# A change to a kernel

A Trainium2 kernel in Tile. Each change is traced through the code before it is run; then its result is given, and at the end why.

## The inputs

From the reference program:

~~~python
D_MODEL = 1024
BATCH = 1
SEQ = 1024
DEPTH = 1
MEM_LEN = 256
N_MIXERS = 4
GROUP_WIDTH = D_MODEL // N_MIXERS
DIL_HEADS = 4
DIL_HEAD_DIM = GROUP_WIDTH // DIL_HEADS
DIL_BRANCHES = ((128, 1), (512, 4), (2048, 16))
ATTN_BLOCK = 128
RET_HEADS = 4
RET_DK = GROUP_WIDTH // RET_HEADS
RET_DV = GROUP_WIDTH // RET_HEADS
RET_CHUNK = 128
GLA_HEADS = 4
GLA_DV = GROUP_WIDTH // GLA_HEADS
GLA_DK = GLA_DV // 2
GLA_GATE_RANK = 16
GLA_TAU = 16.0
GLA_CHUNK = 64
S5_CH = 16
S5_GROUPS = GROUP_WIDTH // S5_CH
S5_STATE = 64
S5_DT_MIN = 1e-3
S5_DT_MAX = 1e-1
MEM_HEADS = 4
MEM_HEAD_DIM = D_MODEL // MEM_HEADS
D_FF = (8 * D_MODEL + 767) // 768 * 256
DEEPNORM_ALPHA = (2 * DEPTH) ** 0.25
DEEPNORM_BETA = (8 * DEPTH) ** -0.25
LN_EPS = 1e-5
NEG_INF = -1e30
D_IN = sum(IN_SIZES)
kernel_name = 'hybrid_dilated_ret_gla_s5_block'
_first_inputs = setup_inputs
_narrow_inputs = setup_inputs
~~~

The reference program's inputs, by name, type and shape:

~~~text
x: float32 [1, 1024, 1024]
mem: float32 [1, 256, 1024]
w_in: float32 [1, 1024, 2832]
ret_gn_g: float32 [1, 256]
gla_w_gate: float32 [1, 16, 128]
gla_b_gate: float32 [1, 128]
gla_gn_g: float32 [1, 256]
s5_a_re: float32 [1, 16, 64]
s5_a_im: float32 [1, 16, 64]
s5_log_dt: float32 [1, 16]
s5_b_re: float32 [1, 16, 64, 16]
s5_b_im: float32 [1, 16, 64, 16]
s5_c_re: float32 [1, 16, 16, 64]
s5_c_im: float32 [1, 16, 16, 64]
s5_d: float32 [1, 16, 16]
s5_w_glu: float32 [1, 256, 256]
s5_b_glu: float32 [1, 256]
w_mix_out: float32 [1, 1024, 1024]
ln_mix_g: float32 [1, 1024]
ln_mix_b: float32 [1, 1024]
w_mem_q: float32 [1, 1024, 1024]
w_mem_kv: float32 [1, 1024, 2048]
w_mem_o: float32 [1, 1024, 1024]
ln_mem_g: float32 [1, 1024]
ln_mem_b: float32 [1, 1024]
w_ff_gate: float32 [1, 1024, 2816]
w_ff_up: float32 [1, 1024, 2816]
w_ff_down: float32 [1, 2816, 1024]
ln_ff_g: float32 [1, 1024]
ln_ff_b: float32 [1, 1024]
~~~

## The kernel

This version passes the check below. Parts that the changes do not touch are left out, as marked.

~~~python
import math
from contextlib import ExitStack
import numpy as np
import concourse.bass as bass
import concourse.tile as tile
from concourse import mybir
F32 = mybir.dt.float32
F32R = mybir.dt.float32r
I32 = mybir.dt.int32
U8 = mybir.dt.uint8
BF16 = mybir.dt.bfloat16
AF = mybir.ActivationFunctionType
# ... lines 13 to 17 left out
D = 1024
KC = D // P
DFF = 2816
NFF = DFF // P
ALPHA = 2.0 ** 0.25
EPS = 1e-5
WCH = 1024
C4 = 37
NPAIR = NFF // 2
NST = NPAIR - 2
NFIRST = 3
# ... lines 29 to 31 left out
class Kernel:
    def __init__(self, ctx, tc, a):
        self.tc, self.nc, self.a, self.es = tc, tc.nc, a, ctx
        self.c4 = ctx.enter_context(tc.tile_pool(name="c4", bufs=C4))
        self.cst = ctx.enter_context(tc.tile_pool(name="cst", bufs=1))
        self.sp = ctx.enter_context(tc.tile_pool(name="sp", bufs=4))
        self.wp = ctx.enter_context(tc.tile_pool(name="wp", bufs=1))
        self.psx = ctx.enter_context(ExitStack())
        self.ps = self.psx.enter_context(tc.tile_pool(name="ps", bufs=2, space=PSUM))
        dr = ctx.enter_context(tc.tile_pool(name="ydr", bufs=1, space=bass.MemoryType.DRAM))
# ... lines 42 to 45 left out
        self.hdr = [{q: dt(f"h{q}{i}", 512) for q in (HV if i < NST else HC)} for i in range(NPAIR)]
        self.tdr = [{q: dt(f"t{q}{i}", 512) for q in ("T1", "T2", "T3", "T4")} for i in range(NST)]
# ... lines 48 to 72 left out
    def next_w(self, ahead=3):
        while self.wq and len(self.wi) <= ahead:
            self.wi.append(self.loadw(*self.wq.pop(0)))
        return self.wi.pop(0)
    def item(self, name, gen, srcs):
        self.items.append((name, gen, srcs))
# ... lines 79 to 90 left out
    def weave(self, mixer, limit, rate=1.0):
        at = {it[0]: i for i, it in enumerate(self.items)}
# ... lines 93 to 113 left out
    def big(self, s, dt=F32):
        t = self.c4.tile([P, 1024], dt, tag="c4", name=self.nm(s))
        i = self.nc.gpsimd.memset(t[:, 0:2].bitcast(F32), 0.0)
        if self.touch is not None:
            self.order(i, self.touch)
        self.touch = i
        return t
# ... lines 121 to 124 left out
    def split(self, hi, lo, src):
        return (self.nc.scalar.copy(out=hi, in_=src),
                self.nc.vector.tensor_tensor(out=lo, in0=src, in1=hi.bitcast(F32), op=ALU.subtract))
    def split_all(self, parts):
        for hi, lo, src in parts:
            self.nc.scalar.copy(out=hi, in_=src)
        for hi, lo, src in parts:
            self.last = self.nc.vector.tensor_tensor(out=lo, in0=src, in1=hi.bitcast(F32), op=ALU.subtract)
    def loadw(self, src, n=1024):
        raw = self.wp.tile([P, WCH], F32, tag="wraw", name=self.nm("wraw"), bufs=3)
        load = self.nc.sync.dma_start(raw[:, :n], src)
        hi = self.wp.tile([P, WCH], F32R, tag="whi", name=self.nm("whi"), bufs=4)
        lo = self.wp.tile([P, WCH], F32R, tag="wlo", name=self.nm("wlo"), bufs=4)
        self.last_load = (load, *self.split(hi[:, :n], lo[:, :n], raw[:, :n]))
# ... lines 139 to 207 left out
    def last_norm(self, tt, g, b, out):
# ... lines 209 to 218 left out
        nc.vector.tensor_scalar(out=t, in0=m, scalar1=c, scalar2=None, op0=ALU.subtract)
# ... lines 220 to 244 left out
    def new_xT(self, s, ks=range(4)):
        return [{k: self.big(s, F32R) for k in ks} for _ in range(2)]
# ... lines 247 to 249 left out
    def mem_load(self):
        m = [[], []]
        for i in range(2):
            raw = self.wp.tile([P, WCH], F32, tag="wraw", name=self.nm("wraw"), bufs=3)
            self.gate(self.nc.sync.dma_start(raw[:, :1024], self.a["memT"][i]), self.last)
            hi, lo = self.big("memh", F32R), self.big("meml", F32R)
            self.split(hi, lo, raw[:, :1024])
            m[0].append(hi)
            m[1].append(lo)
        self.memT = m
    def fill_kv(self):
        m = self.memT
        mem = lambda k: [m[i][k // 4][:, (k % 4) * 256:(k % 4) * 256 + 256] for i in range(2)]
        self.KT = [[self.big("KT", F32R) for _ in range(2)] for _ in range(2)]
# ... lines 264 to 272 left out
        self.V = [[self.big("V", F32R) for _ in range(2)] for _ in range(2)]
        for cg in range(2):
            w = [self.next_w() for _ in range(4)]
# ... lines 276 to 284 left out
    def load_y(self, k):
        raw = self.big("yraw")
        self.gate(self.nc.sync.dma_start(raw, self.ydr[k]), self.late)
        return raw
    def mix_pre(self, hf, anchor):
        raw = [self.big("yraw") for _ in range(2)]
        for k in range(4, 8):
            self.gate(self.nc.sync.dma_start(raw[k // 2 - 2][:, (k % 2) * 512:(k % 2) * 512 + 512],
                                             self.ydr[k][:, hf * 512:(hf + 1) * 512]), anchor)
        self.yT.append(self.new_xT("yT", (2, 3)))
        for k in range(2):
            self.split(self.yT[hf][0][2 + k], self.yT[hf][1][2 + k], raw[k])
# ... lines 297 to 312 left out
    def fill_mixcd(self):
        self.X = []
        for tt in range(NT):
            self.X.append(self.big("X"))
            self.gate(self.nc.sync.dma_start(self.X[tt], self.a["x"][tt]), self.last)
        for c in range(2):
            w = [self.next_w() for _ in range(2)]
            for tt in range(NT):
                yield from self.mix_part(tt, c, w, range(4, 8), ALPHA, False)
    def fill_mixab(self):
        g, b = self.bcast_row("ln_mix_g"), self.bcast_row("ln_mix_b")
        w = [self.next_w() for _ in range(4)]
        self.x1T = [None, None]
        self.mark = None
        for tt in range(NT):
            if tt % 4 == 0:
                hf = tt // 4
                self.yT[hf] = [{**d, **e} for d, e in zip(self.yT[hf], self.new_xT("yT", (0, 1)))]
# ... lines 331 to 345 left out
    def fill_q(self, hf, h):
        xT = self.x1T[hf]
        q = self.t[f"q{hf}{h}"] = [self.big("q", F32R) for _ in range(2)]
# ... lines 349 to 357 left out
    def mem_scores(self, q, h):
        nc = self.nc
        pp = [self.bank("s").rearrange("p (t m) -> p t m", t=2) for _ in range(2)]
# ... lines 361 to 378 left out
    def mem_turn(self, pm):
        pT = [self.big("pT", F32R) for _ in range(2)]
        ps = [self.tr("pt") for _ in range(2)]
# ... lines 382 to 388 left out
    def mem_pv(self, pT, h):
        o = [self.big("oT", F32R) for _ in range(2)]
        ps = self.two("pv")
        ps = [ps[:, :512], ps[:, 512:]]
        for dt in range(2):
            for mt in range(2):
                c = h * 256 + dt * P
                self.mm3(ps[dt], [self.V[i][mt][:, c:c + P] for i in range(2)],
                         [x[:, mt * 512:(mt + 1) * 512] for x in pT], mt == 0, mt == 1)
        self.split_all([[x[:, dt * 512:(dt + 1) * 512] for x in o] + [ps[dt]] for dt in range(2)])
        return o
    def mem_heads(self, hf):
        pm, o = {}, []
        if hf:
            yield "o0"
        yield f"q{hf}0"
        yield f"q{hf}1"
        def scores(h):
            pm[h] = self.mem_scores(self.t.pop(f"q{hf}{h}"), h)
        scores(0)
        yield 6.0
        pT = self.mem_turn(pm.pop(0))
        yield 2.2
        o.append(self.mem_pv(pT, 0))
        yield f"q{hf}2"
        scores(1)
        yield 6.2
        pT = self.mem_turn(pm.pop(1))
        scores(2)
        yield 0.5
        o.append(self.mem_pv(pT, 1))
        yield 2.5
        pT = self.mem_turn(pm.pop(2))
        yield f"q{hf}3"
        o.append(self.mem_pv(pT, 2))
        self.xt_new(1 - hf)
        t0 = 0 if hf else 4
        self.xt(t0)
        oT = self.t[f"o{hf}"] = [[x[i] for x in o] for i in range(2)]
        w, ps = [self.next_w() for _ in range(4)], self.two("wo")
        self.o_part(ps, oT, w, 0, range(2))
        scores(3)
        self.o_part(ps, oT, w, 0, range(2, 6))
        self.o_part(ps, oT, w, 1, range(3))
        pT = self.mem_turn(pm.pop(3))
        self.o_part(ps, oT, w, 1, range(3, 6))
        o.append(self.mem_pv(pT, 3))
        for i in range(2):
            oT[i].append(o[3][i])
        self.ow = w, ps
        self.xt(t0 + 1)
    def xt_new(self, hf):
        if hf:
            self.x1T[1] = self.new_xT("xT")
        else:
            self.xr, self.xv = {}, {}
    def xt(self, t):
        if self.xr is None:
            self.transpose_x(self.X[t], self.x1T[t // 4], t)
        else:
            self.x2_turn(t)
    def x2_turn(self, t):
        th, c0 = t // 4, (t % 4) * P
        for kh in range(2):
            if t % 4 == 0:
                self.xr[kh, th] = [self.big("xr") for _ in range(2)]
            ps = self.tr("xt")
            for k in range(4):
                kk = 4 * kh + k
                self.tp(ps[:, k, :], self.X[t][:, kk * P:(kk + 1) * P])
            for kp in range(2):
                (self.nc.scalar.copy if t >= 6 else self.copy)(self.xr[kh, th][kp].rearrange("p (k t) -> p k t", k=2)[:, :, c0:c0 + P],
                                                                ps[:, 2 * kp:2 * kp + 2, :])
            if t == 3:
                self.x2_version(f"B{kh + 1}1", self.xr[kh, 0])
    def x2_version(self, name, src):
        v = self.xv[name] = [[self.big("xv", F32R) for _ in range(2)] for _ in range(2)]
        for kp in range(2):
            self.split(v[0][kp], v[1][kp], src[kp])
    def x2_sums(self):
        tt = lambda e, o, a, b, op: [e.tensor_tensor(out=o[i], in0=a[i], in1=b[i], op=op) for i in range(2)]
        v, g = self.nc.vector, self.nc.gpsimd
        b11, b12, b21, b22 = [self.xr[q] for q in ((0, 0), (0, 1), (1, 0), (1, 1))]
# ... lines 472 to 484 stand in the diff
            lhs = [oT[i][k // 2][:, (k % 2) * 512 + t * P:(k % 2) * 512 + t * P + P] for i in range(2)]
            r = [x[:, (k % 2) * 512:(k % 2) * 512 + 512] for x in w[k // 2]]
            self.mm3(ps[:, t * 512:(t + 1) * 512], lhs, r, k == 0, k == KC - 1)
    def fill_o(self, hf):
        oT = self.t[f"o{hf}"]
        if hf == 0:
            self.lnm = self.bcast_row("ln_mem_g"), self.bcast_row("ln_mem_b")
        w, pair = self.ow
        for c in range(2):
            if c:
                w = [self.next_w() for _ in range(4)]
            for t in range(4) if c else (2, 0, 3):
                tt = 4 * hf + t
                if t == 0 and not c:
                    for i in range(2):
                        self.o_part(pair, oT, w, i, range(6, KC))
                    for i in range(2):
                        self.residual(self.X[tt + i], slice(0, 512), 0, pair[:, i * 512:(i + 1) * 512], ALPHA)
                    yield 2.6
                    self.xt(2 if hf else 6)
                    yield 0.9
                    continue
                ps = self.bank("wo")
                for k in range(KC):
                    lhs = [oT[i][k // 2][:, (k % 2) * 512 + t * P:(k % 2) * 512 + t * P + P] for i in range(2)]
                    r = [x[:, (k % 2) * 512:(k % 2) * 512 + 512] for x in w[k // 2]]
                    self.mm3(ps, lhs, r, k == 0, k == KC - 1)
                    if k == KC - 1:
                        self.residual(self.X[tt], slice(c * 512, (c + 1) * 512), c, ps, ALPHA)
                        if c:
                            self.layer_norm(self.X[tt], *self.lnm, 2)
                            self.nc.sync.dma_start(self.xdr[tt], self.X[tt])
                    yield 0.65
                if not c and t == 3:
                    self.xt(3 if hf else 7)
                    yield 0.9
                if c and hf and t >= 2:
                    self.xt(tt - 2)
                    yield 0.9
    def memory(self):
        a = self.a
        self.xr = None
        wo = [a["w_o"][c, p] for c in range(2) for p in range(4)]
        self.items, self.fi = [], 0
        for hf in range(2):
            if hf:
                self.item("o0", self.fill_o(0), wo)
            for h in range(4):
                self.item(f"q{hf}{h}", self.fill_q(hf, h), [a["w_q"][2 * h + f] for f in range(2)])
        self.item("o1", self.fill_o(1), wo)
        self.weave(self.mem_heads(0), "q03")
        self.weave(self.mem_heads(1), "q13")
# ... lines 537 to 550 stand in the diff
        for c, raw in zip((0, 512), raws) if len(raws) > 1 else ((0, raws[0]),):
            n = raw.shape[-1]
            self.split(hi[:, c:c + n], lo[:, c:c + n], raw)
        return hi, lo
    def gu_stream(self):
        nc, g = self.nc, self.nc.gpsimd
        wt = lambda: self.wp.tile([P, WCH], F32, tag="wraw", name=self.nm("wraw"), bufs=3)
        def load(t, i, q):
            nc.sync.dma_start(t, self.a["w_gu"][i, q])
            return t
        def sub(o, x, y, op=ALU.subtract):
            g.tensor_tensor(out=o, in0=x, in1=y, op=op)
# ... lines 563 to 583 stand in the diff
    def more_v(self, n):
        while len(self.vi) < n:
            v = next(self.vs, None)
            if v is None:
                break
            self.vi.append(v)
    def next_v(self, ahead=2):
        self.more_v(ahead + 1)
        return self.vi.pop(0)
    def gu_prod(self, ps, name, start):
        w, x = self.next_v(), self.xv[name]
        for m in range(2):
            for k in range(4):
                c = m * 512 + k * P
# ... lines 598 to 605 stand in the diff
        if mid:
            mid()
        for m in self.gu_prod(c, "B21", False):
            if m:
                nc.vector.tensor_tensor(out=h, in0=h, in1=c[1], op=ALU.mult)
            else:
                nc.scalar.activation(out=h, in_=c[0], func=AF.Silu)
        return e1, h
# ... lines 614 to 620 stand in the diff
            tt(v, H(t, m), src[m], H(t, m))
            if m == 0:
                nc.scalar.activation(out=H(t, 0), in_=H(t, 0), func=AF.Silu)
            else:
                tt(v, H(t, 0), H(t, 0), H(t, 1), ALU.mult)
        for m in self.gu_prod(b, "T1", True):
            tt(v, H(q, m), b[m], H(e1, m))
        for m in self.gu_prod(a, "T2", True):
            tt(v, H(u, m), a[m], H(e1, m))
        for m in self.gu_prod(b, "B22", False):
            finish(u, m, b)
        for m in self.gu_prod(a, "T3", False):
            finish(q, m, a)
        a11, a21, a22, a12 = h, H(u, 0), H(q, 0), H(e1, 0)
        d = self.hdr[i]
        st = lambda n, t: nc.sync.dma_start(d[n], t)
        st("A11", a11)
        st("A22", a22)
        if i < NST:
            s1, s2, s3, s4 = H(q, 1), self.half("s2"), H(u, 1), H(e1, 1)
            tt(g, s1, a21, a22)
            st("S1", s1)
            tt(g, s2, s1, a11, ALU.subtract)
            st("S2", s2)
            tt(g, s3, a11, a21, ALU.subtract)
            st("S3", s3)
        else:
            st("A21", a21)
        for m in self.gu_prod(a, "T4", False):
            finish(e1, m, a)
        st("A12", a12)
        if i < NST:
            tt(g, s4, a12, s2, ALU.subtract)
            st("S4", s4)
    def down_stream(self):
        nc = self.nc
        wd = self.a["w_down"]
        for an, bn in self.DOWN:
            for i in range(NST):
                r = self.wp.tile([P, WCH], F32, tag="wraw", name=self.nm("wraw"), bufs=3)
                nc.sync.dma_start(r[:, :512], self.hdr[i][an])
                b = self.tdr[i][bn] if bn[0] == "T" else wd[i + (bn[1] == "2") * NPAIR][
                    :, (bn[2] == "2") * 512:(bn[2] == "2") * 512 + 512]
                nc.sync.dma_start(r[:, 512:], b)
                yield self.versions(r)
# ... lines 666 to 689 stand in the diff
            self.X.append(self.big("X"))
            nc.sync.dma_start(self.X[t], self.xdr[t])
        g, b = self.bcast_row("ln_ff_g"), self.bcast_row("ln_ff_b")
        self.vs = self.down_stream()
        hs = [slice(0, 512), slice(512, 1024)]
        def product(ps, start, evict):
            for i in range(NST):
                w = self.next_v()
                for j in range(4):
                    self.mm3(ps[j], [q[:, j * P:(j + 1) * P] for q in w], [q[:, 512:] for q in w],
                             start and i == 0, i == NST - 1, skip_group_check=True)
                    if i == NST - 1:
                        x, sl, scale = evict(j)
                        nc.vector.scalar_tensor_tensor(out=x[:, sl], in0=x[:, sl], scalar=scale, in1=ps[j],
                                                       op0=ALU.mult, op1=ALU.add)
        L = []
        def last(i, f, q):
            hv, wv = [[self.big("dv", F32R) for _ in range(2)] for _ in range(2)]
            raw = [self.big("dr") for _ in range(2)]
            for t in range(2):
                nc.sync.dma_start(raw[0][:, hs[t]], self.hdr[i][f"A{t + 1}{q}"])
            nc.sync.dma_start(raw[1], self.a["w_down"][f])
            self.split(*hv, raw[0])
            self.split(*wv, raw[1])
            L.append((hv, wv))
        X = self.X
        r = [self.bank("dr") for _ in range(4)]
        product(r, True, lambda j: (X[4 + j], hs[1], ALPHA))
        ac = [self.bank("da") for _ in range(4)]
        product(ac, True, lambda j: (X[j], hs[0], ALPHA))
        last(NST, NST, 1)
        product(ac, False, lambda j: (X[j], hs[1], ALPHA))
        last(NST, NST + NPAIR, 2)
        product(r, False, lambda j: (X[j], hs[1], 1.0))
        last(NST + 1, NST + 1, 1)
        product(ac, False, lambda j: (X[4 + j], hs[1], 1.0))
        last(NST + 1, NST + 1 + NPAIR, 2)
        product(ac, False, lambda j: (X[4 + j], hs[0], ALPHA))
        r = [self.bank("dr") for _ in range(4)]
        product(r, True, lambda j: (X[j], hs[0], 1.0))
        for tt in range(NT):
            for nh in range(2):
                ps = self.bank("dn")
                for i, (hv, wv) in enumerate(L):
                    self.mm3(ps, [x[:, tt * P:(tt + 1) * P] for x in hv], [x[:, hs[nh]] for x in wv],
                             i == 0, i == len(L) - 1)
                self.residual(X[tt], hs[nh], nh, ps, 1.0)
            self.last_norm(tt, g, b, out)
    def load_xk(self, k, eng):
        nc = self.nc
        raw = self.big("xraw")
        self.xh[k], self.xl[k] = self.big("xh", F32R), self.big("xl", F32R)
        for hf in range(2):
            sl = slice(hf * 512, (hf + 1) * 512)
            i = (eng.dma_start(raw[:, sl], self.a["xT"][k][:, sl]), nc.scalar.copy(out=self.xh[k][:, sl], in_=raw[:, sl]),
                 (nc.vector if k < 2 else nc.gpsimd).tensor_tensor(
                     out=self.xl[k][:, sl], in0=raw[:, sl], in1=self.xh[k][:, sl].bitcast(F32), op=ALU.subtract))
            if k < 2:
                self.chain(i)
                if hf == 0:
                    self.w0.append(self.next_w(0))
                    self.chain(self.last_load)
    def chain(self, ins):
        if self.prev is not None:
            for i, e in zip(ins, self.prev):
                self.order(i, e)
        self.prev = ins
    def xm(self, k, sl):
        return [self.xh[k][:, sl], self.xl[k][:, sl]]
    def proj_first(self):
        self.xh, self.xl = [None] * KC, [None] * KC
        self.prev, self.w0 = None, []
        self.pinned = True
        acc = [self.two("p0"), self.two("p0"), [self.bank("p0"), self.bank("p0")]]
        acc = [[a[:, :512], a[:, 512:]] for a in acc[:2]] + acc[2:]
        warm = self.tr("warm").rearrange("p a b -> p (a b)")
        for _ in range(4):
            self.mm(warm[:, :256], self.zero[:, :P], self.zero[:, :256], start=True, stop=True)
        w0 = self.a["w_p0"]
        self.wq += [(w0[0][:, :384], 384), (w0[0][:, 384:], 384)] + [(w0[kp], 768) for kp in range(1, 4)]
# ... lines 770 to 788 left out
        for f in range(2):
# ... lines 790 to 793 left out
            self.su.append(t)
            self.nc.sync.dma_start(self.sur[f][:, 3 * P:], t)
        t = self.big("gq")
# ... lines 797 to 799 left out
    def ev_q(self, name):
        t = [None, None]
        self.t[name] = t
        def evac(hf, ps):
            if hf == 0:
                t[:] = [self.big("q", F32R) for _ in range(2)]
# ... lines 806 to 840 left out
    def fill_v(self, name, n):
        c = 4 if n == 256 else 3
        w = [self.next_w() for _ in range(-(-KC // c))]
        out = []
        for tt in range(NT):
            if tt % 4 == 0:
                out.append(self.big(name))
# ... lines 848 to 867 left out
    def dilated(self, f):
# ... lines 869 to 872 left out
        for h in range(2):
            z = self.big("Z")
            nc.sync.dma_start(z, self.a["dil_bias"][2 * f + h])
            Z.append(z)
        pb, tb = [self.big("dp") for _ in range(2)], [self.big("dpT") for _ in range(3)]
# ... lines 878 to 968 left out
    def head_norm(self, x, v, scale=None):
# ... lines 970 to 972 left out
        g4 = lambda q: q.rearrange("p (t h) -> p t h", h=4)
        s4 = lambda q: q.unsqueeze(1).to_broadcast([P, 4, 4])
        if scale is not None:
            nc.vector.tensor_tensor(out=g4(v), in0=g4(v), in1=s4(scale[1]), op=ALU.mult)
        nc.vector.tensor_scalar(out=v, in0=v, scalar1=1.0 / 64, scalar2=EPS, op0=ALU.mult, op1=ALU.add)
        rs = self.rsqrt(v, 16, "hn")
        if scale is not None:
            nc.vector.tensor_tensor(out=g4(rs), in0=g4(rs), in1=s4(scale[0]), op=ALU.mult)
# ... lines 981 to 991 left out
    def retention(self):
# ... lines 993 to 1000 left out
        kdt = [self.big("kdt") for _ in range(2)]
# ... lines 1002 to 1012 left out
        for tt in range(NT - 1):
# ... lines 1014 to 1021 left out
        for tt in range(NT - 1):
# ... lines 1023 to 1033 left out
        y = [self.big("yb") for _ in range(2)]
# ... lines 1035 to 1066 left out
        for tt in range(NT):
# ... lines 1068 to 1082 left out
    def gla(self):
# ... lines 1084 to 1086 left out
        q = self.big("gq")
# ... lines 1088 to 1097 left out
        for i in range(2):
# ... lines 1099 to 1106 left out
            anchor = nc.vector.tensor_tensor(out=la[:, sl], in0=la[:, sl], in1=z, op=ALU.subtract)
# ... lines 1108 to 1112 left out
        qi, ke, kd = [self.big("qi") for _ in range(2)], None, la
# ... lines 1114 to 1127 left out
        nc.vector.tensor_tensor(out=la.rearrange("p (c n) -> p c n", n=64), in0=bl.to_broadcast([P, 16, 64]),
                                in1=b3, op=ALU.subtract)
# ... lines 1130 to 1159 left out
        y = [self.big("yc") for _ in range(2)]
# ... lines 1161 to 1163 left out
        def scores(tt):
            sl = slice(tt * P, (tt + 1) * P)
            s = self.two("gs").rearrange("p (a n) -> p a n", a=2)
# ... lines 1167 to 1193 left out
        for tt in range(NT):
# ... lines 1195 to 1207 left out
    def exp_precise(self, x, n, s):
# ... lines 1209 to 1215 left out
        v.tensor_scalar(out=k, in0=k, scalar1=M, scalar2=None, op0=ALU.subtract)
# ... lines 1217 to 1226 left out
    def sincos(self, ph, m, fh, fl, sn, cs, anchor=None):
# ... lines 1228 to 1231 left out
        v.tensor_scalar(out=sn, in0=ph, scalar1=M, scalar2=M, op0=ALU.add, op1=ALU.subtract)
        v.tensor_tensor(out=ph, in0=ph, in1=sn, op=ALU.subtract)
        v.tensor_tensor(out=sn, in0=fl, in1=m, op=ALU.mult)
        v.tensor_tensor(out=ph, in0=ph, in1=sn, op=ALU.add)
        v.tensor_scalar(out=sn, in0=ph, scalar1=M, scalar2=M, op0=ALU.add, op1=ALU.subtract)
        v.tensor_tensor(out=ph, in0=ph, in1=sn, op=ALU.subtract)
# ... lines 1238 to 1240 left out
    def s5_setup(self):
# ... lines 1242 to 1250 left out
        are, aim, dt = self.s5a[:, 0:8], self.s5a[:, 8:16], t("dt", 8)
# ... lines 1252 to 1257 left out
        v.tensor_scalar(out=k, in0=k, scalar1=M, scalar2=None, op0=ALU.subtract)
# ... lines 1259 to 1266 left out
        v.tensor_scalar(out=fh, in0=fh, scalar1=3072.0, scalar2=None, op0=ALU.subtract)
        v.tensor_tensor(out=fl, in0=f, in1=fh, op=ALU.subtract)
# ... lines 1269 to 1295 left out
        v.tensor_tensor(out=fi, in0=fi, in1=x, op=ALU.subtract)
# ... lines 1297 to 1303 left out
        v.tensor_tensor(out=bb[0], in0=bb[0], in1=y, op=ALU.subtract)
# ... lines 1305 to 1317 left out
    def s5_powers(self, src, t0, j0, neg, s, eng):
# ... lines 1319 to 1322 left out
        for i in range(2):
# ... lines 1324 to 1332 left out
            for g in range(2):
                r = slice(64 * g, 64 * g + 64)
                o = w4[r, :, :, 16 * g:16 * g + 16]
                if i == 0:
                    v.tensor_tensor(out=o, in0=a4[r], in1=b4[r], op=ALU.subtract)
                elif neg:
                    v.scalar_tensor_tensor(out=o, in0=a4[r], scalar=-1.0, in1=b4[r], op0=ALU.mult, op1=ALU.subtract)
                else:
                    v.tensor_tensor(out=o, in0=a4[r], in1=b4[r], op=ALU.add)
            out.append(w)
        return out
    def s5_tables(self, h):
# ... lines 1345 to 1349 left out
        for i in range(2):
# ... lines 1351 to 1358 left out
            Vw.append(o)
# ... lines 1360 to 1371 left out
        self.s5t.append((Vw, K.rearrange("p (b a c) -> p a b c", a=4, b=2), Cp))
# ... lines 1373 to 1386 left out
    def s5_scan(self, h, Vw, D, rot):
# ... lines 1388 to 1397 left out
        z, zz, s, xs = [self.big("s5z") for _ in range(4)]
        zr, zi, ta, tb = r3(z[:, :512]), r3(z[:, 512:]), r3(zz[:, :512]), r3(zz[:, 512:])
        tt = lambda o, a, b, op: v.tensor_tensor(out=o, in0=a, in1=b, op=op)
# ... lines 1401 to 1411 left out
        tt(zi, zi, tb, ALU.subtract)
# ... lines 1413 to 1420 left out
        tt(xr[:, :, hi], ta[:, :, lo], tb[:, :, lo], ALU.subtract)
# ... lines 1422 to 1438 left out
        tt = lambda o, a, b, op: v.tensor_tensor(out=o, in0=a, in1=b, op=op)
# ... lines 1440 to 1455 left out
    def s5_glu(self, D):
        nc, v, g2 = self.nc, self.nc.vector, self.su
        y = D[0:2]
        for f in range(2):
            gq = D[2 + f]
            v.tensor_scalar(out=gq, in0=g2[f], scalar1=0.25, scalar2=None, op0=ALU.mult)
# ... lines 1462 to 1466 left out
            for tq in range(2):
# ... lines 1468 to 1470 left out
                v.scalar_tensor_tensor(out=y[f].rearrange("p (c t) -> p t c", t=8)[:, 4 * tq:4 * tq + 4, :],
                                       in0=th.rearrange("p (t c) -> p t c", c=P), scalar=1.0,
                                       in1=gq[:, sl].rearrange("p (t c) -> p t c", c=P), op0=ALU.add, op1=ALU.mult)
        self.spill(6, y)
    def s5_start(self):
        nc = self.nc
        W = [self.s5_powers(self.s5["bb"], 0, 4 * h, False, [self.big("s5W") for _ in range(2)], nc.vector)
             for h in range(2)]
        C = [self.s5_powers(self.s5["c"], 8, 4 * h, True, [self.big("s5C") for _ in range(2)], nc.gpsimd)
             for h in range(2)]
        self.s5w, self.s5t = list(zip(W, C)), []
        self.s5r = self.s5_rot(0)
        self.s5D = [self.big("s5D") for _ in range(4)]
        self.s5d3 = [d.rearrange("p (s c) -> p s c", c=P) for d in self.s5D]
    def s5_run(self):
        D = self.s5d3
# ... lines 1487 to 1538 left out
    def spill(self, k, y):
        for i, t in enumerate(y):
# ... lines 1541 to 1600 left out
def host(i):
# ... lines 1602 to 1619 left out
    f["w_gu"] = np.stack([np.stack([np.concatenate([chunks_k(w, t * P, P, range(4 * q, 4 * q + 4)) for w in gu], axis=1)
                                    for t in (p, p + NPAIR) for q in range(2)]) for p in range(NPAIR)])
    f["w_down"] = np.asarray(i["w_ff_down"])[0].reshape(NFF, P, D)
# ... lines 1623 to 1627 left out
    o = dict(dq=0, dk=256, dv=512, rq=768, rk=1024, rv=1280, rg=1536, gq=1792, gk=1920, gv=2048, glow=2304,
             gog=2320, su=2576)
    o["su0"], o["su1"] = o["su"], o["su"] + P
    w0 = np.concatenate([w[:, o[n]:o[n] + P] for n in ("su0", "su1", "gq")], axis=1)
# ... lines 1632 to 1641 left out
    are, aim, ldt, br, bi, cr, ci = [np.asarray(i["s5_" + n])[0] for n in
                                     ("a_re", "a_im", "log_dt", "b_re", "b_im", "c_re", "c_im")]
# ... lines 1644 to 1662 left out
~~~

## The check

Each version is built for the chip and then run in the instruction-level simulator with its race detector on. The run must end, and the outputs must be finite and agree with the reference within bounds. A version can fail by a data race, a semaphore race, a deadlock, NaN or inf, wrong values, a read of memory that it has not written, or a refusal by the build. The simulator fills memory that was never written with NaN and refuses most reads of bytes that still belong to an earlier tile. Tile gives a tile its slot at its first write; tiles of one tag take their slots in the order in which the code first writes them, while other ready work may be reordered; a deadlock over slots is found when the kernel is built.

## Change 1, to the kernel above

~~~diff
--- before.py
+++ after.py
@@ -472,13 +472,13 @@
         tt(v, b11, b12, b11, ALU.subtract)
         self.x2_version("T1", b11)
         tt(v, b11, b22, b11, ALU.subtract)
-        self.x2_version("T2", b11)
         self.qu = [self.big(n) for n in ("gq", "gu2")]
         tt(g, b12, b22, b12, ALU.subtract)
+        tt(g, self.qu, b21, b11, ALU.subtract)
+        self.x2_version("T2", b11)
         self.x2_version("B22", b22)
-        tt(g, b21, b21, b11, ALU.subtract)
         self.x2_version("T3", b12)
-        self.x2_version("T4", b21)
+        self.x2_version("T4", self.qu)
         self.xr = None
     def o_part(self, ps, oT, w, t, ks):
         for k in ks:
@@ -537,14 +537,16 @@
         while self.fill(len(self.items) - 1) is not None:
             pass
     def down_sums(self, i):
-        nc = self.nc
-        raw = [self.big("dw") for _ in range(2)]
-        for r, f in zip(raw, (i, i + NPAIR)):
-            nc.sync.dma_start(r, self.a["w_down"][f])
-        (b11, b12), (b21, b22) = [(q[:, :512], q[:, 512:]) for q in raw]
-        for n, o, x, y in (("T1", b11, b12, b11), ("T3", b12, b22, b12), ("T2", b22, b22, b11), ("T4", b21, b21, b22)):
-            nc.gpsimd.tensor_tensor(out=o, in0=x, in1=y, op=ALU.subtract)
-            nc.sync.dma_start(self.tdr[i][n], o)
+        nc, raw = self.nc, self.dw
+        b11, b12, b21, b22 = [raw[:, q * 256:(q + 1) * 256] for q in range(4)]
+        for c in (0, 256):
+            for r, f in enumerate((i, i + NPAIR)):
+                nc.sync.dma_start(raw[:, r * 512:(r + 1) * 512].rearrange("p (q c) -> p q c", q=2),
+                                  self.a["w_down"][f].rearrange("p (q c) -> p q c", q=2)[:, :, c:c + 256])
+            for n, o, x, y in (("T1", b11, b12, b11), ("T3", b12, b22, b12), ("T2", b22, b22, b11),
+                               ("T4", b21, b21, b22)):
+                nc.gpsimd.tensor_tensor(out=o, in0=x, in1=y, op=ALU.subtract)
+                nc.sync.dma_start(self.tdr[i][n][:, c:c + 256], o)
     def versions(self, *raws):
         hi = self.wp.tile([P, WCH], F32R, tag="whi", name=self.nm("whi"), bufs=4)
         lo = self.wp.tile([P, WCH], F32R, tag="wlo", name=self.nm("wlo"), bufs=4)
@@ -563,21 +565,22 @@
         for i in range(NFIRST):
             for q in range(2):
                 yield self.versions(load(wt(), i, q))
+        r21, r22, s1, s2 = self.g4
         for i in range(NPAIR):
             r11 = load(wt(), i, 0)
             if i >= NFIRST:
                 yield self.versions(r11)
             r12 = load(wt(), i, 1)
-            t = self.g0 if i == 0 else [self.big(n) for n in ("gr", "gr", "gs", "gs")]
-            r21, r22, s1, s2 = load(t[0], i, 2), load(t[1], i, 3), t[2], t[3]
+            load(r21, i, 2)
+            load(r22, i, 3)
             sub(s1, r21, r22, ALU.add)
             if i >= NFIRST:
                 yield self.versions(r12)
+            yield self.versions(s1)
             sub(s2, s1, r11)
-            yield self.versions(s1)
             sub(r21, r11, r21)
+            yield self.versions(s2)
             sub(r12, r12, s2)
-            yield self.versions(s2)
             yield self.versions(r12)
             yield self.versions(r21)
             yield self.versions(r22)
@@ -598,8 +601,8 @@
                 self.mm3(ps[m], [q[:, c:c + P] for q in w], [q[k // 2][:, (k % 2) * 512:(k % 2) * 512 + 512] for q in x],
                          start and k == 0, k == 3, skip_group_check=True)
             yield m
-    def gu_first(self, i, e1=None, mid=None):
-        nc, e1 = self.nc, e1 or self.big("ge")
+    def gu_first(self, i, mid=None):
+        nc, e1 = self.nc, self.dw if i == 2 else self.ge[i % 2]
         c, h = [self.bank("gc") for _ in range(2)], self.half("h")
         for m in self.gu_prod(c, "B11", True):
             nc.scalar.copy(out=e1[:, m * 512:m * 512 + 512], in_=c[m])
@@ -614,7 +617,7 @@
     def gu_rest(self, i, e1, h):
         nc, v, g = self.nc, self.nc.vector, self.nc.gpsimd
         a, b = [[self.bank(q) for _ in range(2)] for q in ("ga", "gb")]
-        q, u = self.qu if i == 0 else [self.big(n) for n in ("gq", "gu2")]
+        q, u = self.qu
         H = lambda t, m: t[:, m * 512:m * 512 + 512]
         tt = lambda e, o, x, y, op=ALU.add: e.tensor_tensor(out=o, in0=x, in1=y, op=op)
         def finish(t, m, src):
@@ -666,24 +669,24 @@
     DOWN = [("S1", "T1"), ("A11", "B11"), ("S2", "T2"), ("S4", "B22"), ("S3", "T3"), ("A22", "T4"), ("A12", "B21")]
     def ffn(self, out):
         nc = self.nc
+        self.g4 = [self.big(n) for n in ("gr", "gr", "gs", "gs")]
         self.vi, self.vs = [], self.gu_stream()
         self.psx.close()
         self.ps = self.psx.enter_context(self.tc.tile_pool(name="pf", bufs=8, space=PSUM, reuse_waits="tile"))
         self.bank = lambda s: self.ps.tile([P, 512], F32, tag="b", name=self.nm(s))
         self.tr = lambda s: self.bank(s).rearrange("p (a b) -> p a b", a=4)
-        e = [self.big("ge") for _ in range(NFIRST)]
-        f = [self.gu_first(0, e[0])]
+        self.ge, self.dw = [self.big("ge") for _ in range(2)], self.big("dw")
+        f = [self.gu_first(0)]
         self.xt(6)
         def mid():
             self.xt(7)
-            self.g0 = [self.big(n) for n in ("gr", "gr", "gs", "gs")]
             self.x2_sums()
-        f.append(self.gu_first(1, e[1], mid))
-        f.append(self.gu_first(2, e[2]))
+        f.append(self.gu_first(1, mid))
+        f.append(self.gu_first(2))
         for i in range(NPAIR):
-            if i >= 2:
-                self.down_sums(i - 2)
             self.gu_rest(i, *(f[i] if i < NFIRST else self.gu_first(i)))
+            if i >= NFIRST - 1:
+                self.down_sums(i - NFIRST + 1)
         self.xv = None
         self.X = []
         for t in range(NT):
~~~

### Trace

1. The hunks.
 - `x2_sums`: "T4" goes into `self.qu` (two c4 tiles) instead of in place into `b21`. The T2 versions are taken after `qu` is allocated.
 - `down_sums`: two fresh `dw` tiles become one kept `self.dw`, used in two column halves.
 - `gu_stream`: per-trip `gr, gr, gs, gs` tiles become the kept `self.g4`; two yields move.
 - `gu_first`: `e1` is `self.dw` for i == 2, else `self.ge[i % 2]`.
 - `gu_rest`: `q, u` are always `self.qu`.
 - `ffn`: allocates g4 (4), ge (2) and dw (1) at its start. `down_sums` runs after `gu_rest`.

2. Values in `x2_sums`. `b11` becomes b12-b11 (T1), then b22-T1 (T2). `tt(g, self.qu, b21, b11, ALU.subtract)` gives b21-T2, the quantity the old line put into `b21`. It follows the second vector write of `b11` in code order, so it reads T2. `tt(g, b12, b22, b12, ...)` reads `b22` and does not change it, so B22 and T3 keep their meaning. `o[i]` over a two-element list works for `self.qu`. All operands are F32 in SBUF, legal for GpSimd. `qu` is fully written, [P,1024] each, before `x2_version("T4", self.qu)` splits it. Is `qu` overwritten too early? Its next writer is `tt(v, H(q, m), b[m], H(e1, m))` in `gu_rest(0)`, later in code; Tile tracks that write-after-read.

3. Slots of tag c4, 37 of them, now with seven long-lived tiles. Can the allocations wait on each other for ever? At the start of `ffn` the tiles that later code still needs are X[6], X[7], xr (4 lists of 2 = 8), and xv B11 and B21 (4 each = 8): 18. Everything else of the memory stage has its last access already emitted. g4, ge and dw add 7, giving 25. `xt(6)` and `xt(7)` allocate nothing, since `t % 4` is not 0 there, and release X[6] and X[7]: 23.
 - T1 versions: 27.
 - qu: 29.
 - T2 versions: 33.
 - B22 versions: 37, full with all 8 xr tiles still counted.
 - T3 needs 4. `b11` (2) ends with the T2 split and the qu subtraction. `b21` (2) ends with the qu subtraction and the old B21 split. `b22` (2) ends with the B22 split and the b12 subtraction. All are emitted before T3's memsets and none needs T3. Six free: 31+4 = 35.
 - T4 needs 4 with 2 free; `b12` (2) ends with the T3 split, which does not wait on T4. 33+4 = 37.

4. That sum is exact, so does `half` also draw from c4? Its body is left out. In the old code, T4's four tiles came while e (3), g0 (4), qu (2), the 28 xv tiles and `b21` (2) were counted: 39. It fitted because g0 tiles could be released earlier: s1, s2 and r21 by splits feeding on whi slots freed by B11 and B21 products, then r22 after the T1 product. That leaves 35, so the half live at that point (h of trip 0) could have fitted. The printed code does not prove where `half` lives. Its width of 512 against tag c4's 1024 points to another tag, but that is inference. What is printed closes at 37 of 37; a further kept c4 tile would be an unseen line.

5. The memsets in `big` are chained through `self.touch` on GpSimd. Might a waiting memset hold back a GpSimd subtraction that frees its slot? The qu and b12 subtractions are emitted before the T2, B22, T3 and T4 memsets, and a memset cannot be placed until its slot is released. T2's and B22's memsets need no release from those subtractions. No cycle appears.

6. `gu_stream`. `self.g4` is set before `self.gu_stream()` is created, and the body runs only at the first `next_v`. Trip 0: r11, r12 load into wraw; g4[0] and g4[1] load quarters 2 and 3; s1 = r21+r22. Yield s1; s2 = s1-r11; r21 = r11-r21; yield s2; r12 = r12-s2; yield r12, r21, r22. The formulas are the old ones. The order r11, r12, s1, s2, r12, r21, r22 matches the consumption B11, B21, T1, T2, B22, T3, T4. Trip 3 yields raw r12 before its in-place subtraction, as needed.
 Trip 1 reloads g4[0] after the previous splits of r21 and r22 in code order; the wait is on splits whose whi/wlo slots are freed by earlier products. No later instruction is needed. wraw has 3 slots, two used per trip, and r11 still holds its own at `sub(r21, r11, r21)`, since that is its last access.

7. The rotation of `e1`. f[0] uses ge[0], f[1] ge[1], f[2] dw. `gu_rest(2)` finishes with dw: `st("A12", a12)` from its first half and `st("S4", s4)` from its second. Only then does `down_sums(0)` load into dw. Trip 3 uses ge[1], emitted after `gu_rest(1)`; trip 4 uses ge[0] after `gu_rest(0)`; trip 10 uses ge[0] after trip 8. Each overwrite comes after the last use in code, so the dependency is a write-after-read on a completed DMA, which Tile's semaphores carry.

8. The index of `down_sums`: `i >= NFIRST - 1` begins at i = 2 with argument 0 and ends at i = 10 with 8. NST = 9, so tdr entries 0 to 8 are each written once. `down_stream` reads them after the loop.

9. The data in `down_sums`. With c = 0, f = i fills raw 0:512 as [P,2,256]: columns 0:256 and 512:768 of the weight row, which are b11 and b12. f = i+11 fills 512:1024 with b21 and b22. With c = 256 the other columns come. Sums: T1 = b12-b11, T3 = b22-b12, T2 = b22-T1, T4 = b21-T2, unchanged and elementwise. Stores cover `[:, 0:256]` and then `[:, 256:512]`, the whole 512 width. Source and destination shapes both read [P,2,256], with dim 0 the partitions and later dims inside the row, as the Trainium skill's SBUF page requires.

10. Is the second half's load safe against the first half's stores from the same bytes? The Trainium skill's DMA page says that one queue does not order two DMAs, so the completion semaphore must. The overlap lies inside one tile and Tile emits that wait. The waits run forward in code order: store, then load, then GpSimd, so no cycle forms on the sync queue.

11. The end of `ffn`. X takes 8 slots after all 37 have had their last access. The four `last` calls add 16 dv tiles and two dr at a time: well below 37. PSUM allocation keeps its order; no bank request moved. Nothing still names `self.g0`.

12. Weighing. No value error, unwritten read or unordered access was found. The riskiest access is the T4 version allocation at 37 of 37 slots; it closes with `self.x2_version("T3", b12)`, whose split releases b12, and with the qu subtraction that released `b21` sooner. A kept c4 tile in lines left out would turn it into a build-time deadlock. The forecast is a pass.

Verdict before the run: it passes the check (chance of passing: 85 in 100).

### Result

The version passed the check.

## Why change 1 passed

A near version deadlocked:

~~~text
DeadlockException: Deadlock detected!
Tile xv1143_7839 (needed by I-7840, InstMemset from kernel.py::116) is waiting for a slot of tag 'c4' of pool 'c4' (bufs=37); all of that tag's slots are held by dw1096_7629, dw1097_7631, ge1094_7625, ge1095_7627, gq1131_7803, gr1091_7615, gr1092_7617, gs1093_7619, gu21132_7805, xr1004_7099, xr1005_7101, xv1043_7354, xv1044_7356, xv1045_7358, xv1046_7360, xv1048_7373, xv1049_7375, xv1050_7377, xv1051_7379, xv1123_7777, xv1124_7779, xv1125_7781, xv1126_7783, xv1127_7791, xv1128_7793, xv1129_7795, xv1130_7797, xv1133_7809, xv1134_7811, xv1135_7813, xv1136_7815, xv1137_7823, xv1138_7825, xv1139_7 [cut]
[cut]
~~~

From that version to this one (the hunks that bear on the fault; 7 others are left out):

~~~diff
--- before.py
+++ after.py
@@ -473,11 +473,11 @@
         self.x2_version("T1", b11)
         tt(v, b11, b22, b11, ALU.subtract)
-        self.x2_version("T2", b11)
         self.qu = [self.big(n) for n in ("gq", "gu2")]
         tt(g, b12, b22, b12, ALU.subtract)
+        tt(g, self.qu, b21, b11, ALU.subtract)
+        self.x2_version("T2", b11)
         self.x2_version("B22", b22)
-        tt(g, b21, b21, b11, ALU.subtract)
         self.x2_version("T3", b12)
-        self.x2_version("T4", b21)
+        self.x2_version("T4", self.qu)
         self.xr = None
     def o_part(self, ps, oT, w, t, ks):
~~~

The tightest place is the allocation of the T4 versions in `x2_sums`, because tag c4 has 37 slots. Seven tiles are kept throughout (`g4` four, `ge` two, `dw` one). `qu` takes two and seven version sets of four take 28, so the total is exactly 37. `x2_version` allocates all four tiles before its first split, so the source of T4 must not occupy slots of its own.

`tt(g, self.qu, b21, b11, ALU.subtract)` ensures that. It is the last reader of `b21`, and `self.x2_version("T4", self.qu)` reads tiles that are kept anyway.

The near version also kept seven, by the names in the message (`gr` and `gs` three, `ge` two, `dw` two). It wrote the difference in place, `tt(g, b21, b21, b11, ALU.subtract)`, and split T4 from `b21`. Its need was 7 + 2 + 28 + 2 = 39. The message shows `xv1143` waiting while `xr1004` and `xr1005`, by count `b21`, are still held. T4 likely had two of its four tiles; that end of the list is cut. The split that would free `b21` needs the tiles that wait for `b21`. The message lists the other kept tiles as held too; the lines that use them there are not printed.

The rule that a slot is given at first write comes from the check's text; that it is freed only after the last access is inferred from the message. The deadlock is found at build, so nothing reaches a chip.

The trace in hindsight. The forecast was right. Step 3 decided it: the recount gives 23, 27, 29, 33, 37, then 31 + 4 = 35 and 33 + 4 = 37. Step 12 names the same place and the line that frees `b21`. 

Step 4 rested on the left-out body of `half` and guessed another tag. The near version's message supports that: its list, apparently in name order, goes from `gu21132` to `xr1004` with no h tile, although h of trips 1 and 2 was live. The same list supports step 3's assumption that no other memory-stage tile is still held; of its 37 entries three are cut off and a fourth is cut in part. Step 4's account of why the old code fitted with 39 is not run here.

To carry over. When a change keeps tiles of a full tag alive for a whole phase, count the slots at the tightest allocation, including the source tiles of a split whose outputs are all allocated before it runs. Check whether that source can lie in tiles that are kept anyway.
